# A change to a kernel

A Trainium2 kernel in raw Bass. Each change is traced through the code before it is run; then its result is given, and at the end why.

## The inputs

From the reference program:

~~~python
D_MODEL = 1024
BATCH = 1
SEQ = 512
DEPTH = 1
CHUNK = 64
Q_BLOCK = 128
TOKEN_BLOCK = 128
EPS = 1e-6
SB_HEADS = 8
SB_HEAD_DIM = 64
SB_WIDTH = SB_HEADS * SB_HEAD_DIM
MLA_HEADS = 8
MLA_NOPE_DIM = 64
MLA_ROPE_DIM = 32
MLA_QK_DIM = MLA_NOPE_DIM + MLA_ROPE_DIM
MLA_V_DIM = 64
MLA_Q_RANK = 384
MLA_KV_RANK = 256
MLA_WIDTH = MLA_HEADS * MLA_V_DIM
ROPE_THETA = 10000.0
MIX_WIDTH = SB_WIDTH + MLA_WIDTH
IN_SPLITS = (SB_WIDTH, 2 * SB_WIDTH, 3 * SB_WIDTH,
             3 * SB_WIDTH + MLA_Q_RANK,
             3 * SB_WIDTH + MLA_Q_RANK + MLA_KV_RANK)
IN_PROJ_WIDTH = 3 * SB_WIDTH + MLA_Q_RANK + MLA_KV_RANK + MLA_ROPE_DIM
PEER_HEADS = 8
PEER_N_KEYS = 128
PEER_N_EXPERTS = PEER_N_KEYS * PEER_N_KEYS
PEER_KEY_DIM = 256
PEER_HALF_DIM = PEER_KEY_DIM // 2
PEER_TOPK = 16
HEAD_DIM = 64
N_HEADS = D_MODEL // HEAD_DIM
ML_HEADS = N_HEADS // 4
FOX_HEADS = (N_HEADS - ML_HEADS) // 2
MOBA_HEADS = N_HEADS - ML_HEADS - FOX_HEADS
FOX_W = FOX_HEADS * HEAD_DIM
def setup_inputs(seed=0):
    out = dict(first_inputs(seed))
    for name, value in second_inputs(seed + 1).items():
        if name != "x":
            out[name + "_2"] = value
    return out
def setup_inputs(seed=0):
    import zlib
    import numpy as np
    out = dict(_drawn_inputs(seed))
    spreads = {}
    factors = {'attn_norm': 2.718,
     'cq_norm': 5.819,
     'ckv_norm': 3.772,
     'q_norm': 5.11,
     'k_norm': 5.144,
     'sb_out_norm': 5.322,
     'mla_out_norm': 5.332,
     'ffn_norm': 8.0,
     'peer_w_q': 5.248,
     'peer_sub_keys': 5.24,
     'peer_u': 5.77,
     'peer_v': 5.215,
     'b_ada_2': 7.261,
     'norm1_g_2': 8.0,
     'norm2_g_2': 22.819,
     'fox_f_bias_2': 25.389,
     'fox_q_g_2': 23.049,
     'fox_k_g_2': 25.532,
     'ml_conv_b_2': 64.0,
     'ml_i_bias_2': 64.0,
     'ml_f_bias_2': 43.493,
     'ml_h_g_2': 64.0,
     'moba_q_g_2': 24.601,
     'moba_k_g_2': 22.799,
     'ml_conv_w_2': 6.075}
    for name, (base, spread) in spreads.items():
        noise = np.random.default_rng([zlib.crc32(name.encode()), seed]).standard_normal(out[name].shape)
        drawn = base * np.exp(spread * noise) if base else spread * noise
        out[name] = __import__('jax').numpy.asarray(drawn.astype(out[name].dtype))
    for name, factor in factors.items():
        out[name] = (out[name] * factor).astype(out[name].dtype)
    return out
~~~

## The kernel

This version passes the check below. Parts that the changes do not touch are left out, as marked.

~~~python
from contextlib import ExitStack
import math
import numpy as np
import concourse.bass as bass
import concourse.mybir as mybir
F32 = mybir.dt.float32
F32R = mybir.dt.float32r
BF16 = mybir.dt.bfloat16
I32 = mybir.dt.int32
U32 = mybir.dt.uint32
ALU = mybir.AluOpType
ACT = mybir.ActivationFunctionType
# ... lines 13 to 15 left out
T = 512
TB = T // P
# ... lines 18 to 21 left out
SB_H, HD = 8, 64
# ... lines 23 to 29 left out
ML_H, FOX_H, MOBA_H = 4, 6, 6
SM_H = FOX_H + MOBA_H
# ... lines 32 to 43 left out
def program(nc, a, out):
    with ExitStack() as ctx:
# ... lines 46 to 50 left out
        def sem(name):
            return ctx.enter_context(nc.semaphore(name))
# ... lines 53 to 58 left out
        hT, hT_r = sb_twin("hT", [P, KD, T])
# ... lines 60 to 64 left out
        ones = sb("ones", [P, T])
# ... lines 66 to 71 left out
        GQ, GK = 2, 2 + SM_H
        gains = sb("gains", [P, GK + SM_H])
# ... lines 74 to 81 left out
        def view(start, *dims, of=None):
            n = math.prod(dims)
            assert start + n <= ARENA, (start, dims)
            ap = arena[:, start:start + n] if of is None else of[:, :]
            if len(dims) == 2:
                ap = ap.rearrange("p (a b) -> p a b", b=dims[1])
            if len(dims) == 3:
                ap = ap.rearrange("p (a b c) -> p a b c", b=dims[1], c=dims[2])
            return ap
# ... lines 91 to 125 left out
        def norm_T(tag, src, segments, dst, dstT, gain_cols=None, shift_cols=None, gain_row=None,
# ... lines 127 to 133 left out
            with nc.Block() as block:
# ... lines 135 to 143 left out
                def _(act):
# ... lines 145 to 157 left out
                    for k in range(kt):
                        act.wait_ge(turned, k + 1)
                        o, i = dstT[:, k, :], psum[k % 4][:, 0:nt * P]
                        if shift_cols is not None:
                            ins = nc.scalar.activation(o, i, ACT.Identity, scale=gain_cols(k), bias=shift_cols(k))
# ... lines 163 to 213 left out
        def attention(tag, kind, heads, K, scratch, stage, q_gain, k_gain, v, dst, mask, kbias=None,
# ... lines 215 to 217 left out
            qT, kT = view(s0 + 768, 512), view(s0 + 1280, 512)
# ... lines 219 to 236 left out
            with nc.Block() as block:
# ... lines 238 to 242 left out
                def _(pool):
                    nc.gpsimd.memset(qT[K:, :], 0.0)
                    pool.drain()
                    nc.gpsimd.memset(kT[K:, :], 0.0)
# ... lines 247 to 257 left out
                def _(pe):
# ... lines 259 to 270 left out
                    def score(h, tb):
                        n = width(tb)
                        pe.wait_ge(probs_ready, TB * h + tb + 1)
                        nc.tensor.matmul(s_ps[tb % AHEAD][:, 0:n], qT[:, tb * P:(tb + 1) * P], kT[:, 0:n],
# ... lines 275 to 346 left out
                def _(act):
# ... lines 348 to 364 left out
                    def block_of(h, tb):
                        n, b = width(tb), tb % AHEAD
                        s = s_ps[b][:, 0:n]
                        if kind == "softmax":
                            act.wait_ge(ready_for_exp, TB * h + tb + 1)
                            act.wait_ge(turned, TB * h + tb + 1)
                            nc.scalar.activation(probs[:, b, 0:n], s, ACT.Exp, bias=peak[:, tb:tb + 1],
                                                 accum_out=total[:, tb:tb + 1]).then_inc(probs_ready, 1)
                        elif kind == "mlstm":
                            act.wait_ge(scores, TB * h + tb + 1)
                            act.wait_ge(probs_ready, TB * h + tb + 1)
                            nc.scalar.activation(work[:, b, 0:n], decay_ps[b][:, 0:n], ACT.Exp,
                                                 bias=decay[1](tb, h)).then_inc(half, 1)
                        else:
# ... lines 379 to 384 left out
                            nc.scalar.activation(work[:, b, 0:n], work[:, b, 0:n], ACT.Ln,
                                                 bias=1.0).then_inc(half, 1)
# ... lines 387 to 425 left out
                def _(dve):
# ... lines 427 to 433 left out
                    def prepare(h):
                        if stage:
                            dve.wait_ge(k_turned, h + 1)
                            dve.wait_ge(scores, TB * h)
                            if k_gain is None:
                                nc.vector.tensor_copy(kT[0:K, :], k_ps[0:K, :]).then_inc(k_ready, 1)
                            elif kbias:
                                nc.vector.tensor_scalar(kT[0:K, :], k_ps[0:K, :], k_gain(h), None, ALU.mult)
                                nc.vector.tensor_copy(kT[K:K + 1, :], kbias(h)).then_inc(k_ready, 1)
                            else:
                                nc.vector.tensor_scalar(kT[0:K, :], k_ps[0:K, :], k_gain(h), None,
                                                        ALU.mult).then_inc(k_ready, 1)
                        else:
                            dve.wait_ge(scores, TB * h)
                            nc.vector.tensor_copy(kT[0:K, :], qk_T(h)[1]).then_inc(k_ready, 1)
# ... lines 449 to 530 left out
        GT = 2 * P
        U_RING, V_RING, DIAG, Q_T, SC = 0, R * D, 2 * R * D, 2 * R * D + R * P, 2 * R * D + R * P + 2 * GT
        W_Q = SC + 2 * PH * 2 * PN
# ... lines 534 to 574 left out
        with nc.Block() as block:
# ... lines 576 to 625 left out
            def _(pe):
# ... lines 627 to 629 left out
                for i in range(2):
                    nc.tensor.transpose(psum[0][0:SM_H, P + 8 + i:P + 9 + i], bias_row[0:1, i, 0:SM_H], ident[0:1, 0:1])
# ... lines 632 to 635 left out
            def _(dve):
# ... lines 637 to 664 left out
                nc.vector.tensor_copy(bias_cols[0:SM_H, :], psum[0][0:SM_H, P + 8:P + 10])
# ... lines 666 to 919 left out
        (pads_zeroed, q_turned, k_turned, q_ready, k_ready, scored, logged, ready_for_exp, probs_ready, turned, turned_out,
         summed, stored) = attention_sems
        counts_from_zero(attention_sems)
        UNITS = 4 * SB_H
        class Att:
            pass
        def att_places(group, gap, offsets, sb_kT, mla_kT, sb_qT, mla_qT, s_ps, t_ps, o_ps, k_ps, q_ps, scratch, shared):
# ... lines 927 to 929 left out
            p.kT, p.qT = (sb_kT, mla_kT), (sb_qT, mla_qT)
# ... lines 931 to 938 left out
        def due(p, slot, stage):
            at = slot - p.offsets[stage]
            u = at // p.gap
            return u + p.group * UNITS if at % p.gap == 0 and 0 <= u < UNITS else None
        def head_due(p, slot, lead):
            at = slot + lead
            n = at // (2 * p.gap)
            return n + p.group * UNITS // 2 if at % (2 * p.gap) == 0 and 0 <= n < UNITS // 2 else None
        def head_bufs(p, head):
            kind, h = head // SB_H % 2, head % SB_H
            n = len(p.kT[kind])
            return kind, h, n, p.qT[kind][head % n], p.kT[kind][head % n]
# ... lines 951 to 971 left out
        def copy_q(p, act, head):
# ... lines 973 to 976 left out
            after(act, scored, 2 * (head - n) + 2)
            nc.scalar.activation(qT[0:K, :], p.q_ps[0:K, 0:GT], ACT.Copy,
                                 scale=gains[0:K, 0:1] if kind else float(HD) ** -0.5).then_inc(q_ready, 1)
        def copy_k(p, dve, head):
            kind, h, n, _, kT = head_bufs(p, head)
# ... lines 982 to 984 left out
            after(dve, scored, 2 * (head - n) + 2)
            if kind:
                nc.vector.tensor_scalar(kT[0:K, :], p.k_ps[0:K, 0:p.n_max], gains[0:K, 1:2], None,
                                        ALU.mult).then_inc(k_ready, 1)
            else:
                nc.vector.tensor_copy(kT[0:K, :], p.k_ps[0:K, 0:p.n_max]).then_inc(k_ready, 1)
        def score(p, pe, u):
            kind, h, tb, n = unit_of(p, u)
            _, _, _, qT, kT = head_bufs(p, u // 2)
# ... lines 994 to 998 left out
            nc.tensor.matmul(s[:, 0:n], qT[:, u % 2 * P:(u % 2 + 1) * P], kT[:, 0:n], start=True, stop=False)
            nc.tensor.matmul(s[:, tb * P:n], ident_bf[:, :], (chunk_mask if kind else strict_mask)[:, :], start=False,
                             stop=True).then_inc(scored, 1)
        def log_one_plus(p, act, u):
# ... lines 1003 to 1006 left out
            act.wait_ge(scored, u + 1)
# ... lines 1008 to 1012 left out
            nc.scalar.activation(o, o, ACT.Ln, bias=1.0).then_inc(logged, 1)
        def before_exp(p, dve, u):
            kind, h, tb, n = unit_of(p, u)
            s = p.s_ps[u % len(p.s_ps)][:, 0:n]
            if kind:
                dve.wait_ge(scored, u + 1)
# ... lines 1019 to 1021 left out
            dve.wait_ge(logged, u // UNITS * (UNITS // 2) + u % UNITS + 1)
# ... lines 1023 to 1030 left out
        def exponents(p, act, u):
# ... lines 1032 to 1034 left out
            if kind:
                after(act, stored, u - 1)
                nc.scalar.activation(p.probs[:, 0:n], p.s_ps[u % len(p.s_ps)][:, 0:n], ACT.Exp, bias=peak[:, u % 2:u % 2 + 1],
# ... lines 1038 to 1040 left out
        def turn_probs(p, pe, u):
# ... lines 1042 to 1044 left out
            if p.shared and (u + 1) // 2 + 1 <= UNITS:
# ... lines 1046 to 1054 left out
        def sum_values(p, pe, u):
# ... lines 1056 to 1058 left out
            if p.shared and u // 2 + 2 <= UNITS:
# ... lines 1060 to 1086 left out
        A_SLOTS = range(-3, 2 * UNITS + 8)
# ... lines 1088 to 1238 left out
        BE = B0 + att_b.gap * UNITS + 4
# ... lines 1240 to 1284 left out
        conv_k = view(PROJ_SB + 5632, 2, T)
        log_f, m_i = view(PROJ_SB + 6656, T), view(PROJ_SB + 7168, T)
# ... lines 1287 to 1289 left out
        ss_2, ml_cols = view(SMALL2, 2, 2 * SM_H), view(SMALL2 + 48, 2, 2, ML_H)
# ... lines 1291 to 1295 left out
        class Gates:
            def __init__(self, at, n):
                self.pre, self.t = view(at, GT), view(at + GT, GT)
                self.cum, self.bias, self.top, self.floor = (view(at + 2 * GT + i * n, n) for i in range(4))
        gate_of = [Gates(W_Q, GT), Gates(18432, T)]
# ... lines 1301 to 1333 left out
        g2_pre, g2_log, g2_done, g2_floor = sem("g2_pre"), sem("g2_log"), sem("g2_done"), sem("g2_floor")
        g2_turned, cols_ready = sem("g2_turned"), sem("cols_ready")
        conv_loaded, conv_summed, conv_ready = sem("conv_loaded"), sem("conv_summed"), sem("conv_ready")
# ... lines 1337 to 1340 left out
        row_moved, ones_ready = sem("row_moved"), sem("ones_ready")
# ... lines 1342 to 1360 left out
        def load_w_out_a(sync, i):
            if i < 2:
                sync.wait_ge(in2_summed, 9 + i)
            else:
                sync.wait_ge(stored, 3 * UNITS)
# ... lines 1366 to 1372 left out
        def rms_square(act, g, i):
            act.drain()
            after(act, r2_summed, 2 * g + i)
            nc.scalar.activation(squares_of[g].rearrange("p n d -> p (n d)"), proj2_of[g][:, i, 0:SM_QK],
                                 ACT.Square).then_inc(r2_squared, 1)
        def rms_reduce(dve, g, i):
            dve.wait_ge(r2_squared, 2 * g + i + 1)
            ins = nc.vector.tensor_reduce(ss_2[:, i, :], squares_of[g], AX, ALU.add)
            if i == 1:
                dve.drain()
                both = ss_2.rearrange("p b n -> p (b n)")
                ins = nc.vector.tensor_scalar(both, both, 1.0 / HD, EPS, ALU.mult, ALU.add)
            ins.then_inc(r2_summed, 1)
# ... lines 1386 to 1391 left out
        def rms_scale(dve, g, i):
            dve.wait_ge(r2_ready, g + 1)
            heads = proj2_of[g][:, i, 0:SM_QK].rearrange("p (n d) -> p n d", d=HD)
            nc.vector.tensor_tensor(heads, heads, ss_2[:, i, :].unsqueeze(2).to_broadcast([P, 2 * SM_H, HD]),
                                    ALU.mult).then_inc(r2_scaled, 1)
        def gates_add(dve, g, ps):
            nc.vector.tensor_scalar(gate_of[g].pre[0:NG, :], ps[0:NG, 0:GT], gate_bias[0:NG, 0:1], None, ALU.add)
            nc.vector.tensor_scalar(m_i[MF:MF + ML_H, g * GT:(g + 1) * GT], ps[MF:MF + ML_H, GT:2 * GT],
                                    gate_bias[MF:MF + ML_H, 1:2], None, ALU.add).then_inc(g2_pre, 1)
        def gates_log(act, g):
            pre, t = gate_of[g].pre, gate_of[g].t
# ... lines 1403 to 1407 left out
            nc.scalar.activation(t[0:NG, :], t[0:NG, :], ACT.Ln, bias=1.0).then_inc(g2_log, 1)
        def gates_sum(dve, g):
            w, n, r = gate_of[g], (g + 1) * GT, slice(MF, MF + ML_H)
            dve.wait_ge(places_ready, g + 1)
            nc.vector.tensor_scalar(w.bias[0:SM_H, 0:n], w.bias[0:SM_H, 0:n], bias_cols[0:SM_H, 1:2], None, ALU.mult)
# ... lines 1413 to 1418 left out
            nc.vector.scalar_tensor_tensor(out=w.bias[0:SM_H, 0:n], in0=w.cum[0:SM_H, 0:n], scalar=bias_cols[0:SM_H, 0:1],
                                           in1=w.bias[0:SM_H, 0:n], op0=ALU.mult, op1=ALU.add)
            nc.vector.tensor_tensor(w.bias[r, 0:n], m_i[r, 0:n], w.cum[r, 0:n], ALU.subtract)
            dve.drain()
            nc.vector.tensor_tensor_scan(w.top[r, 0:n], w.bias[r, 0:n], w.bias[r, 0:n], 0.0, ALU.max, ALU.max)
# ... lines 1424 to 1426 left out
            nc.vector.tensor_scalar(w.top[r, 0:n], w.top[r, 0:n], -1.0, None, ALU.mult).then_inc(g2_done, 1)
        def gates_floor(act, g):
            o = gate_of[g].floor[MF:MF + ML_H, g * GT:(g + 1) * GT]
            act.wait_ge(g2_done, g + 1)
            nc.scalar.activation(o, o, ACT.Exp, scale=-1.0).then_inc(g2_floor, 1)
        def gates_turn(pe, g, ps):
            r = slice(MF, MF + ML_H)
            pe.wait_ge(g2_floor, g + 1)
            for i, rows_of in enumerate((gate_of[g].top, gate_of[g].floor)):
# ... lines 1436 to 1454 left out
        def silu(act, g):
# ... lines 1456 to 1461 left out
            nc.scalar.activation(conv_k[:, :, g * GT:(g + 1) * GT], conv_out_of[g][:, 2:4, :], ACT.Silu).then_inc(conv_ready, 1)
# ... lines 1463 to 1468 left out
        def gate_square(act, g):
            act.wait_ge(stored, (3 + g) * UNITS)
# ... lines 1471 to 1494 left out
        def o2_turn(pe, g, k):
            if k == 0:
                pe.wait_ge(stored, (3 + g) * UNITS)
# ... lines 1498 to 1509 left out
                                       start=(k == 0), stop=(k == KD - 1))
            if k == KD - 1:
                ins.then_inc(o2_summed, 1)
        def o2_add(dve, g, b, banks):
            tb = 2 * g + b
            dve.wait_ge(o2_summed, tb + 1)
            dve.wait_ge(g_copied, 1)
            for half in range(2):
                c = slice(half * 512, (half + 1) * 512)
                nc.vector.tensor_tensor(rows[:, tb, c], banks[half][:, :], gate_row[:, c], ALU.mult)
            dve.drain()
            nc.vector.tensor_tensor(x[:, tb, :], x[:, tb, :], rows[:, tb, :], ALU.add).then_inc(o2_added, 1)
        class Att2:
            pass
        def att2_places(g, gap, offsets, q_lead, s_ps, decay_ps, t_ps, o_ps, k_ps, q_ps, qT, kT, probs, probsT, work0, rows_in_k,
                        o_beside_s):
            p = Att2()
            p.o_beside_s = o_beside_s
            p.g, p.gap, p.offsets, p.q_lead, p.n_max = g, gap, offsets, q_lead, GT * (g + 1)
            p.s_ps, p.decay_ps, p.t_ps, p.o_ps, p.k_ps, p.q_ps = s_ps, decay_ps, t_ps, o_ps, k_ps, q_ps
            p.qT, p.kT, p.probs, p.probsT, p.work0, p.rows_in_k = qT, kT, probs, probsT, work0, rows_in_k
            p.U0, p.E0, p.H0, p.L0 = (2 + g) * UNITS, 2 * UNITS + 2 * SM_H * g, UNITS + SM_H * g, UNITS + 2 * ML_H * g
            return p
        def due2(p, slot, stage):
            at = slot - p.offsets[stage]
            return at // p.gap if at % p.gap == 0 and 0 <= at // p.gap < UNITS else None
        def head2_due(p, slot, lead):
            at = slot + lead
            return at // (2 * p.gap) if at % (2 * p.gap) == 0 and 0 <= at // (2 * p.gap) < SM_H else None
        def unit2(p, u):
            tb = 2 * p.g + u % 2
            return u // 2, tb, (tb + 1) * P, u // 2 >= SM_H
        def turn_head2(p, pe, h):
            if h == 0:
                pe.wait_ge(r2_scaled, 2 * p.g + 2)
            pe.wait_ge(q_ready, p.H0 + h)
            pe.wait_ge(k_ready, p.H0 + h)
            for b in range(2):
                ins = nc.tensor.transpose(p.q_ps[0:HD, b * P:(b + 1) * P], proj2_of[p.g][:, b, h * HD:(h + 1) * HD], ident[:, :])
            ins.then_inc(q_turned, 1)
            for tb in range(2 * p.g + 2):
                ins = nc.tensor.transpose(p.k_ps[0:HD, tb * P:(tb + 1) * P],
                                          proj2_of[tb // 2][:, tb % 2, SM_W + h * HD:SM_W + (h + 1) * HD], ident[:, :])
            ins.then_inc(k_turned, 1)
        def copy_q2(p, act, h):
            act.wait_ge(k_turned if p.o_beside_s else q_turned, p.H0 + h + 1)
            act.wait_ge(scored, p.U0 + 2 * (h - len(p.qT)) + 2 if h >= len(p.qT) else p.U0)
            nc.scalar.activation(p.qT[h % len(p.qT)][0:HD, :], p.q_ps[0:HD, 0:GT], ACT.Copy,
                                 scale=gains[0:HD, GQ + h:GQ + h + 1]).then_inc(q_ready, 1)
        def copy_k2(p, engine, scaled, h):
            engine.wait_ge(k_turned, p.H0 + h + 1)
            engine.wait_ge(scored, p.U0 + 2 * (h - len(p.kT)) + 2 if h >= len(p.kT) else p.U0)
            scaled(p.kT[h % len(p.kT)][0:HD, :], p.k_ps[0:HD, 0:p.n_max], gains[0:HD, GK + h:GK + h + 1]).then_inc(k_ready, 1)
        def scaled_dve(out, src, gain):
            return nc.vector.tensor_scalar(out, src, gain, None, ALU.mult)
        def scaled_act(out, src, gain):
            return nc.scalar.activation(out, src, ACT.Copy, scale=gain)
        def score2(p, pe, u):
            h, tb, n, ml = unit2(p, u)
            s = p.s_ps[u % 2][:, 0:n]
            t = slice(u % 2 * P, u % 2 * P + P)
            if u >= 2:
                if unit2(p, u - 2)[3]:
                    pe.wait_ge(ready_for_exp, p.U0 + u - 1)
                else:
                    pe.wait_ge(probs_ready, p.E0 + u - 1)
            if p.o_beside_s and u >= 3:
                pe.wait_ge(stored, p.U0 + u - 2)
            if ml:
                if p.o_beside_s and u > 2 * SM_H:
                    pe.wait_ge(logged, p.L0 + u - 2 * SM_H)
                if h == SM_H:
                    pe.wait_ge(conv_ready, p.g + 1)
                    pe.wait_ge(g2_done, p.g + 1)
                nc.tensor.matmul(s, conv_q_of[p.g][:, h - SM_H, t], conv_k[:, (h - SM_H) // 2, 0:n], start=True, stop=True)
                o, m = p.decay_ps[u % 2][:, 0:n], MF + h - SM_H
                nc.tensor.matmul(o, ident[:, m:m + 1].to_broadcast([P, P]), gate_of[p.g].bias[:, 0:n],
                                 start=True, stop=False)
            else:
                o = s
# ... lines 1590 to 1597 stand in the diff
                    if h == 0:
                        pe.wait_ge(g2_done, p.g + 1)
                    nc.tensor.matmul(s, p.qT[h % len(p.qT)][0:HD, t], p.kT[h % len(p.kT)][0:HD, 0:n], start=True, stop=False)
                    nc.tensor.matmul(s, ident[:, h:h + 1].to_broadcast([P, P]), gate_of[p.g].bias[:, 0:n],
                                     start=False, stop=False)
            nc.tensor.matmul(o[:, tb * P:n], ident_bf[:, :], causal_mask[:, :], start=False, stop=True).then_inc(scored, 1)
        def exp_decay2(p, act, u):
            h, tb, n, ml = unit2(p, u)
            if ml:
                act.wait_ge(scored, p.U0 + u + 1)
                act.wait_ge(ready_for_exp, p.U0 + u)
                act.wait_ge(cols_ready, p.g + 1)
                nc.scalar.activation(p.work0[:, 0:n], p.decay_ps[u % 2][:, 0:n], ACT.Exp,
                                     bias=ml_cols[:, 0, u % 2, h - SM_H:h - SM_H + 1]).then_inc(logged, 1)
        def before_exp2(p, dve, u):
            h, tb, n, ml = unit2(p, u)
            s = p.s_ps[u % 2][:, 0:n]
            if not ml:
                dve.wait_ge(scored, p.U0 + u + 1)
                dve.wait_ge(probs_ready, p.E0 + max(u - 1, 0))
                nc.vector.tensor_reduce(peak[:, u % 2:u % 2 + 1], s, AX, ALU.max, negate=True).then_inc(ready_for_exp, 1)
                return
            dve.wait_ge(logged, p.L0 + u - 2 * SM_H + 1)
            dve.wait_ge(turned, p.U0 + u - 1)
            nc.vector.scalar_tensor_tensor(out=p.probs[u % 2][:, 0:n], in0=s, scalar=HD ** -0.5, in1=p.work0[:, 0:n],
                                           op0=ALU.mult, op1=ALU.mult,
                                           accum_out=total2[:, u % 4:u % 4 + 1]).then_inc(ready_for_exp, 1)
        def exponents2(p, act, u):
            h, tb, n, ml = unit2(p, u)
            if not ml:
                act.wait_ge(ready_for_exp, p.U0 + u + 1)
                act.wait_ge(turned, p.U0 + max(u - 1, 0))
                act.wait_ge(stored, p.U0 + max(u - 3, 0))
                nc.scalar.activation(p.probs[u % 2][:, 0:n], p.s_ps[u % 2][:, 0:n], ACT.Exp, bias=peak[:, u % 2:u % 2 + 1],
                                     accum_out=total2[:, u % 4:u % 4 + 1]).then_inc(probs_ready, 1)
        def turn_probs2(p, pe, u):
            h, tb, n, ml = unit2(p, u)
            if ml:
                pe.wait_ge(ready_for_exp, p.U0 + u + 1)
            else:
                pe.wait_ge(probs_ready, p.E0 + u + 1)
            pe.wait_ge(turned_out, p.U0 + u)
            for j in range(tb + 1):
                ins = nc.tensor.transpose(p.t_ps[:, j * P:(j + 1) * P], p.probs[u % 2][:, j * P:(j + 1) * P], ident[:, :])
            ins.then_inc(turned, 1)
        def copy_probs2(p, engine, copy, u):
            h, tb, n, ml = unit2(p, u)
            engine.wait_ge(turned, p.U0 + u + 1)
            engine.wait_ge(summed, p.U0 + u)
            copy(p.probsT[:, 0:n], p.t_ps[:, 0:n]).then_inc(turned_out, 1)
        def sum_values2(p, pe, u):
            h, tb, n, ml = unit2(p, u)
            pe.wait_ge(turned_out, p.U0 + u + 1)
            pe.wait_ge(stored, p.U0 + u)
            if p.o_beside_s and u + 1 < UNITS:
                if unit2(p, u + 1)[3]:
                    pe.wait_ge(ready_for_exp, p.U0 + u + 2)
                else:
                    pe.wait_ge(probs_ready, p.E0 + u + 2)
            for j in range(tb + 1):
                v = (mvo_of[j // 2][:, j % 2, (h - SM_H) * HD:(h - SM_H + 1) * HD] if ml else
                     proj2_of[j // 2][:, j % 2, SM_QK + h * HD:SM_QK + (h + 1) * HD])
                ins = nc.tensor.matmul(p.o_ps[u % 2], p.probsT[:, j * P:(j + 1) * P], v, start=(j == 0), stop=(j == tb))
            ins.then_inc(summed, 1)
        def store_out2(p, dve, u):
            h, tb, n, ml = unit2(p, u)
            r, t = recip2[:, u % 4:u % 4 + 1], total2[:, u % 4:u % 4 + 1]
            dve.wait_ge(summed, p.U0 + u + 1)
            if ml:
                nc.vector.scalar_tensor_tensor(out=r, in0=t, scalar=-1.0, in1=ml_cols[:, 1, u % 2, h - SM_H:h - SM_H + 1],
                                               op0=ALU.mult, op1=ALU.max)
                dve.drain()
                nc.vector.tensor_tensor(t, t, r, ALU.max)
                dve.drain()
            nc.vector.reciprocal(r, t)
            dve.drain()
            nc.vector.tensor_scalar(rows[:, tb, h * HD:(h + 1) * HD], p.o_ps[u % 2], r, None, ALU.mult).then_inc(stored, 1)
        att2_a = att2_places(0, 3, (0, 1, 2, 3, 4, 5, 7, 8), 2, psum[4:6], [psum[7]] * 2, psum[6],
                             [psum[5][:, GT:GT + HD], psum[4][:, GT:GT + HD]], psum[7][:, GT:], psum[7],
                             [late[:, 1024:1280]], [late[:, 1280:1536]],
# ... lines 1678 to 1682 left out
        Y0 = U2 + 3 * UNITS + 6
# ... lines 1684 to 1755 left out
        def block2_act(act, slot):
# ... lines 1757 to 1771 left out
            if 7 <= slot < 7 + KD:
                k = slot - 7
                act.wait_ge(b_turned, 2 * KD + k + 1)
                nc.scalar.activation(hT_of[0][:, k, :], IN2_BANKS[k % 3][:, 0:GT], ACT.Identity, scale=mod_gain[:, k:k + 1],
                                     bias=mod[:, SH1 + k:SH1 + k + 1]).then_inc(b_copied, 1)
# ... lines 1777 to 1794 left out
            if slot == R0:
                act.wait_ge(q_summed, 4 * PH)
                rms_square(act, 0, 0)
            if slot == R0 + 2:
                rms_square(act, 0, 1)
# ... lines 1800 to 1824 left out
        def block2_dve(dve, slot):
# ... lines 1826 to 1832 left out
            if slot == R0 + 1:
                rms_reduce(dve, 0, 0)
            if slot == R0 + 3:
                rms_reduce(dve, 0, 1)
            if slot == R0 + 5:
                rms_scale(dve, 0, 0)
            if slot == R0 + 6:
                rms_scale(dve, 0, 1)
# ... lines 1841 to 1875 left out
        with nc.Block() as block:
            @block.sync
            def _(sync):
                for Q in range(1, PH + 1):
                    load_w_q(sync, Q)
                sync.wait_ge(stored, 2 * UNITS)
# ... lines 1882 to 1897 left out
            def _(pool):
# ... lines 1899 to 1905 left out
                for i in range(STEPS + 1):
                    for j in range(PK):
                        if i == 2 * PH + 5 and j == 0:
                            pool.wait_ge(q_copied, 2 * PH)
                            pool.wait_ge(sc_summed, 2 * PH)
                            nc.gpsimd.memset(gate_of[0].bias, 0.0)
                            pool.drain()
                            nc.gpsimd.iota(gate_of[0].bias[0:SM_H, :], [[1, GT]], base=0, channel_multiplier=0,
# ... lines 1914 to 1999 left out
            def _(act):
                def share_exp(s):
                    act.wait_ge(best_ready, s + 1)
                    nc.scalar.activation(best_exp, best, ACT.Exp, bias=best_neg, accum_out=best_sum).then_inc(exp_done, 1)
# ... lines 2004 to 2017 left out
                def in_background(slot):
# ... lines 2019 to 2026 left out
                    if slot in (BE, BE + 1):
                        tb = 2 + slot - BE
                        act.wait_ge(stored, 2 * UNITS)
# ... lines 2030 to 2195 left out
                                                ALU.add).then_inc(b_mean, 1)
                    if slot in (N4_0 + 3, N4_0 + 4):
                        tb = 2 + slot - N4_0 - 3
                        dve.wait_ge(b_rstd, 2)
                        nc.vector.scalar_tensor_tensor(out=rows[:, tb, :], in0=x[:, tb, :], scalar=rstd[:, 0, tb:tb + 1],
                                                       in1=ffn_gain[:, :], op0=ALU.mult, op1=ALU.mult).then_inc(b_normed, 1)
                for s in range(AHEAD):
                    for c in range(2):
                        choose_half(s, c)
                    choose_pairs(s)
                    choose_places(s)
                    choose_experts(s)
                for i in range(STEPS + 1):
                    s = i + AHEAD
                    for j in range(PK):
                        if i < STEPS:
                            dot(i, j)
                            if j == PK - 1:
                                dve.drain().then_inc(pre_ready, 1)
                        if i >= 1 and j == 0:
                            weigh(i - 1)
                        if i >= 1 and j in DVE_J:
                            add_value(i - 1, j)
                        if i >= PH + 1 and i % PH == 1 and j == 0:
                            add(i // PH - 1)
                        if s < STEPS:
                            if j in (0, 2):
                                choose_half(s, j // 2)
                            if j == 4:
                                choose_pairs(s)
                            if j == 6:
                                choose_places(s)
                            if j == 8:
                                choose_experts(s)
                        in_background(i * PK + j - B0)
                        block2_dve(dve, i * PK + j - C0)
                add(TB - 1)
        hT_r_late = hT_r[:, :, :].rearrange("p k t -> p (k t)")[:, 2048:4096].rearrange("p (k t) -> p k t", t=GT)
        def h_rows_b(k, b):
            return rows_r[:, 2 + b, k * P:(k + 1) * P], hT_r_late[:, k, b * P:(b + 1) * P]
        def h_all_b(k):
            return rows_r[:, 2:4, k * P:(k + 1) * P], hT_r_late[:, k, :].rearrange("p (b t) -> p b t", t=P)
        def split_h_b(dve, k):
            return split(dve, hT_of[1][:, k, :].rearrange("p (b t) -> p b t", t=P), *h_all_b(k))
        ORDER_B = [8, 9, 2, 3, 4, 5, 6, 7, 0, 1]
        GM = KD * (2 * NG + ML_W)
        raw_at, part_at = (X2, Y2), (0, 6144)
        w_high, w_low = ([{n: view_r(at + d, KD * n) for n in (384, ML_W, 2 * NG + ML_W)} for at in part_at] for d in (3072, 0))
        w_split, loaded_by = sem("w_2_split"), [16 * 5, 16 * 5]
        def width_b(i):
            return 2 * NG + ML_W if ORDER_B[i] == 8 else TILES_2[ORDER_B[i]][1]
        def raw_b(i):
            return view(raw_at[i % 2], KD * width_b(i))
        def parts_b(i, at, n):
            return [of[i % 2][width_b(i)][:, at:at + KD * n].rearrange("p (k n) -> p k n", n=n) for of in (w_high, w_low)]
        def load_b(sync, i):
            t = ORDER_B[i]
            if t == 8:
                sync.wait_ge(gates_zeroed, 3)
                w_g, w_mq = view(raw_at[0], KD, 2 * NG), view(raw_at[0] + KD * 2 * NG, KD, ML_W)
                for c0, n, at in ((FF0, FOX_H, 0), (MF0, ML_H, MF), (MI0, ML_H, NG + MF)):
                    sync.dma_start(w_g[:, :, at:at + n], w_in_2[:, :, c0:c0 + n]).then_inc(w_2_loaded[0], 16)
                sync.dma_start(w_mq, w_in_2[:, :, MQK0:MQK0 + ML_W]).then_inc(w_2_loaded[0], 16)
                return
            after(sync, w_split, i - 1)
            c0, n = TILES_2[t]
            sync.dma_start(raw_b(i).rearrange("p (k n) -> p k n", n=n), w_in_2[:, :, c0:c0 + n]).then_inc(w_2_loaded[i % 2], 16)
        def count_b(i):
            return loaded_by[i % 2] + 16 * (i // 2 + 1 + (3 if i % 2 == 0 else 0))
        def load_first_b(sync):
            for i in range(2):
                load_b(sync, i)
        def zero_gates(pool):
            nc.gpsimd.memset(view(raw_at[0], KD, 2 * NG), 0.0).then_inc(gates_zeroed, 1)
            nc.gpsimd.memset(gate_of[1].bias, 0.0)
            nc.gpsimd.memset(conv_q_of[1], 0.0).then_inc(conv_padded, 1)
            pool.drain()
            nc.gpsimd.iota(gate_of[1].bias[0:SM_H, :], [[1, T]], base=0, channel_multiplier=0,
                           allow_small_or_imprecise_dtypes=True).then_inc(places_ready, 1)
        norm_T("n5_", x, [(0, D)], rows, hT_of[1], gain_cols=lambda k: mod_gain[:, k:k + 1],
# ... lines 2276 to 2287 stand in the diff
            @block.tensor
            def _(pe):
                for i, t in enumerate(ORDER_B):
                    banks = psum[i % 4 * 2:i % 4 * 2 + 2]
                    pe.wait_ge(w_split, i + 1)
                    if i >= 4:
                        pe.wait_ge(in2_copied, S0 + i - 3)
                    at = KD * 2 * NG if t == 8 else 0
                    for j in range(2):
                        for k in range(KD):
                            if t == 8:
                                product(banks[0][0:NG, j * GT:(j + 1) * GT],
                                        [part[:, k, j * NG:(j + 1) * NG] for part in parts_b(i, 0, 2 * NG)], h_all_b(k),
                                        k == 0, k == KD - 1)
                    for j in range(2):
                        for k in range(KD):
                            if t >= 8:
                                ins = product(banks[9 - t][:, j * GT:(j + 1) * GT],
                                              [part[:, k, j * P:(j + 1) * P] for part in parts_b(i, at, ML_W)], h_all_b(k),
                                              k == 0, k == KD - 1)
                            else:
                                n = TILES_2[t][1]
                                ins = product(banks[j][:, 0:n], h_rows_b(k, j), [part[:, k, :] for part in parts_b(i, 0, n)],
                                              k == 0, k == KD - 1)
                    ins.then_inc(in2_summed, 1)
            @block.scalar
            def _(act):
                for i, t in enumerate(ORDER_B):
                    banks = psum[i % 4 * 2:i % 4 * 2 + 2]
                    act.wait_ge(in2_summed, S0 + i + 1)
                    if t < 8:
                        for b in range(2):
                            ins = nc.scalar.copy(proj2_dst(1, t)[:, b, :], banks[b][:, 0:TILES_2[t][1]])
                        ins.then_inc(in2_copied, 1)
                    else:
                        conv_load(act, 1, t - 8, banks[9 - t])
                        act.wait_ge(g2_pre, 2)
                        act.drain().then_inc(in2_copied, 1)
                    if i == 1:
                        gates_log(act, 1)
                    if i == 3:
                        gates_floor(act, 1)
                    if i == 4:
# ... lines 2331 to 2339 stand in the diff
            def _(dve):
                def split_b(i):
                    dve.wait_ge(w_2_loaded[i % 2], count_b(i))
                    if i >= 2:
                        dve.wait_ge(in2_summed, S0 + i - 1)
                    split(dve, raw_b(i), w_high[i % 2][width_b(i)], w_low[i % 2][width_b(i)]).then_inc(w_split, 1)
                nc.vector.tensor_copy(conv_in_of[1][:, :, 0:CONV - 1], conv_tail)
                for i in range(S0):
                    split_b(i)
                    if i == 2:
                        dve.wait_ge(in2_summed, S0 + 1)
                        gates_add(dve, 1, psum[0])
                        gates_sum(dve, 1)
                    if i == 3:
                        for j in range(2):
                            conv_sum(dve, 1, j)
# ... lines 2356 to 2369 stand in the diff
        B_SLOTS = range(-4, 2 * UNITS + 8)
# ... lines 2371 to 2382 stand in the diff
            @block.tensor
            def _(pe):
                gates_turn(pe, 1, psum[3])
                for slot in B_SLOTS:
                    if (u := due2(att2_b, slot, 6)) is not None:
                        if u == 0:
                            pe.wait_ge(cols_ready, 2)
                        sum_values2(att2_b, pe, u)
                    if (u := due2(att2_b, slot, 4)) is not None:
                        turn_probs2(att2_b, pe, u)
                    if (u := due2(att2_b, slot, 0)) is not None:
                        score2(att2_b, pe, u)
                    if (h := head2_due(att2_b, slot, 4)) is not None:
                        turn_head2(att2_b, pe, h)
            @block.scalar
            def _(act):
                for slot in B_SLOTS:
                    if (u := due2(att2_b, slot, 3)) is not None:
                        exponents2(att2_b, act, u)
                    if (u := due2(att2_b, slot, 1)) is not None:
                        exp_decay2(att2_b, act, u)
                    if (h := head2_due(att2_b, slot, 2)) is not None:
                        copy_q2(att2_b, act, h)
            @block.vector
            def _(dve):
                gates_cols(dve, 1, psum[3])
                for slot in B_SLOTS:
                    if (u := due2(att2_b, slot, 7)) is not None:
                        store_out2(att2_b, dve, u)
                    if (u := due2(att2_b, slot, 5)) is not None:
                        copy_probs2(att2_b, dve, nc.vector.tensor_copy, u)
                    if (u := due2(att2_b, slot, 2)) is not None:
                        before_exp2(att2_b, dve, u)
                    if (h := head2_due(att2_b, slot, 2)) is not None:
                        copy_k2(att2_b, dve, scaled_dve, h)
        with nc.Block() as block:
            @block.tensor
            def _(pe):
                def row_tile(k):
                    for b in range(2):
                        o2_step(pe, 1, b, k, psum[2 * b:2 * b + 2], w_out_b[0][:, k, :] if k < 6 else w_out_b[1][:, k - 6, :])
                pe.wait_ge(w_out_loaded, 96)
                for k in range(4):
                    o2_turn(pe, 1, k)
                for k in range(6):
                    pe.wait_ge(y2_copied, KD + k + 1)
                    row_tile(k)
                    if k + 4 < 6:
                        o2_turn(pe, 1, k + 4)
                for k in (6, 7):
                    o2_turn(pe, 1, k)
                for k in (6, 7):
                    pe.wait_ge(y2_copied, KD + k + 1)
                    row_tile(k)
            @block.scalar
            def _(act):
                gate_square(act, 1)
                for k in range(2):
                    o2_copy(act, 1, k)
                gate_rms(act, 1)
                for k in range(2, KD):
                    o2_copy(act, 1, k)
            @block.vector
            def _(dve):
                gate_reduce(dve, 1)
                gate_apply(dve, 1, ml_gain_b)
                for b in range(2):
                    o2_add(dve, 1, b, psum[2 * b:2 * b + 2])
        act_value = ones
        act_high, act_low = view_r(0, KF, T), view_r(KF * T, KF, T)
        GU = 2 * KF * T
        GU_SIZE = 2 * KD * P
        w_gu = [view(GU + i * GU_SIZE, KD * 2, P) for i in range(2)]
        w_gu_parts = [(view_r(GU + (2 + i) * GU_SIZE, KD * 2, P), view_r(GU + i * GU_SIZE, KD * 2, P)) for i in range(2)]
        DN_SLOTS = 4
        w_dn = view(GU + 4 * GU_SIZE, DN_SLOTS, D)
        w_dn_parts = view_r(GU, DN_SLOTS, D), view_r(GU + 4 * GU_SIZE, DN_SLOTS, D)
        silu_g = view(GU + 4 * GU_SIZE + DN_SLOTS * D, 2, T)
        gu_loaded, dn_loaded = [sem("gu_loaded0"), sem("gu_loaded1")], [sem(f"dn_loaded{i}") for i in range(DN_SLOTS)]
        gu_split, gu_summed, silu_ready, act_ready = sem("gu_split"), sem("gu_summed"), sem("silu_ready"), sem("act_ready")
        dn_split, dn_used, dn_added, stored_out = sem("dn_split"), sem("dn_used"), sem("dn_added"), sem("stored_out")
        act_f = view_r(GU + 4 * GU_SIZE + DN_SLOTS * D + 2 * T, 2, 2 * T).rearrange("p s (a t) -> p s a t", a=2)
# ... lines 2465 to 2605 left out
def kernel(**inputs):
# ... lines 2607 to 2616 left out
    out = nc.dram_tensor("out", (1, T, D), F32, kind="ExternalOutput").ap()
# ... lines 2618 to 2620 left out
~~~

## The check

Each version is built for the chip and then run in the instruction-level simulator with its race detector on. The run must end, and the outputs must be finite and agree with the reference within bounds. A version can fail by a data race, a semaphore race, a deadlock, NaN or inf, wrong values, a read of memory that it has not written, or a refusal by the build. The simulator fills memory that was never written with NaN and refuses most reads of bytes that still belong to an earlier tile. The race detector takes semaphore waits and drains, with what follows from them, as order. Queue order serves between TensorE's matmuls and transposes, except in the row-tile case below; on another engine it does not order a compute instruction's write after an earlier compute instruction's read, whatever the distance. It also counts as data races, when nothing orders them, two engines on one PSUM bank and 32-partition quadrant, reads included; two matmuls from different row tiles of one tiling mode into one bank and quadrant; and two Pool instructions in which different Q7 cores both read or both write the same 16 partitions, the cores being counted from each operand's start partition. A wait on an engine's compute instruction covers its earlier compute instructions. Most reads of SBUF or PSUM bytes last written under another tensor's name are refused, padding included.

## Change 1, to the kernel above

~~~diff
--- before.py
+++ after.py
@@ -1590,8 +1590,8 @@
                 pe.wait_ge(q_ready, p.H0 + h + 1)
                 pe.wait_ge(k_ready, p.H0 + h + 1)
                 if p.rows_in_k:
+                    pe.wait_ge(rows_moved[h % len(p.kT)], 16 * (h // len(p.kT) + 1))
                     if h == 0:
-                        pe.wait_ge(row_moved, 16 * SM_H)
                         pe.wait_ge(ones_ready, 1)
                     nc.tensor.matmul(s, p.qT[h % len(p.qT)][0:HD + 1, t], p.kT[h % len(p.kT)][0:HD + 1, 0:n], start=True, stop=False)
                 else:
@@ -2276,12 +2276,23 @@
                shift_cols=lambda k: mod[:, SH1 + k:SH1 + k + 1], loads=load_first_b, pool_part=zero_gates,
                parts=split_h_b, tbs=B_TBS)
         S0 = len(TILES_2)
-        kT_b, qT_b = view(0, SM_H, T), view(6144 + 2048, 2, GT)
+        KT_SLOTS = 4
+        rows_moved = [sem(f"row_moved{i}") for i in range(KT_SLOTS)]
+        kT_b, qT_b = view(20992, KT_SLOTS, T), view(6144 + 2048, 2, GT)
+        def move_row(sync, h):
+            if h < KT_SLOTS:
+                sync.wait_ge(conv_ready, 2)
+                sync.wait_ge(g2_done, 2)
+            else:
+                sync.wait_ge(scored, 3 * UNITS + 2 * (h - KT_SLOTS) + 2)
+            sync.dma_start(kT_b[HD:HD + 1, h % KT_SLOTS, :], gate_of[1].bias[h:h + 1, :]).then_inc(rows_moved[h % KT_SLOTS], 16)
         with nc.Block() as block:
             @block.sync
             def _(sync):
                 for i in range(2, S0):
                     load_b(sync, i)
+                for h in range(KT_SLOTS):
+                    move_row(sync, h)
             @block.gpsimd
             def _(pool):
                 nc.gpsimd.nop()
@@ -2331,9 +2342,9 @@
                         silu(act, 1)
                     if i == 5:
                         rms_square(act, 1, 0)
+                    if i == 6:
+                        rms_square(act, 1, 1)
                     if i == 7:
-                        rms_square(act, 1, 1)
-                    if i == 8:
                         rms_exp(act, 1)
                 gate_sig(act, 1)
             @block.vector
@@ -2356,14 +2367,12 @@
                     if i == 4:
                         for j in range(2, 4):
                             conv_sum(dve, 1, j)
-                    if i == 7:
-                        rms_reduce(dve, 1, 0)
-                    if i == 8:
-                        rms_reduce(dve, 1, 1)
-                for b in range(2):
-                    rms_scale(dve, 1, b)
+                    if i in (6, 7):
+                        rms_reduce(dve, 1, i - 6)
+                    if i in (8, 9):
+                        rms_scale(dve, 1, i - 8)
         att2_b = att2_places(1, 2, (0, 1, 2, 3, 4, 5, 6, 7), 2, psum[0:2], psum[6:8], psum[2], [psum[3][:, 0:HD]] * 2, psum[4], psum[5],
-                             [qT_b[:, i, :] for i in range(2)], [kT_b[:, h, :] for h in range(SM_H)],
+                             [qT_b[:, i, :] for i in range(2)], [kT_b[:, i, :] for i in range(KT_SLOTS)],
                              [view(6144 + i * T, T) for i in range(2)], view(6144 + 2 * T, T), view(6144 + 3 * T, T), True, False)
         w_out_b = [view(X2, 6, D), view(9216, 2, D)]
         ml_gain_b = view(9216 + 2 * D, ML_W)
@@ -2371,12 +2380,12 @@
         with nc.Block() as block:
             @block.sync
             def _(sync):
-                for h in range(SM_H):
-                    sync.dma_start(kT_b[HD:HD + 1, h, :], gate_of[1].bias[h:h + 1, :]).then_inc(row_moved, 16)
                 sync.dma_start(w_out_b[0][:, 0:3, :], w_out_all[:, 0:KFOX, :]).then_inc(w_out_loaded, 16)
                 sync.dma_start(w_out_b[0][:, 3:6, :], w_out_all[:, KFOX + KML:KD, :]).then_inc(w_out_loaded, 16)
                 sync.dma_start(w_out_b[1], w_out_all[:, KFOX:KFOX + KML, :]).then_inc(w_out_loaded, 16)
                 sync.dma_start(ml_gain_b, a["ml_h_g_2"].to_broadcast([P, ML_W])).then_inc(ml_gain_loaded, 16)
+                for h in range(KT_SLOTS, SM_H):
+                    move_row(sync, h)
             @block.gpsimd
             def _(pool):
                 nc.gpsimd.memset(qT_b[HD:HD + 1, :, :], 1.0).then_inc(ones_ready, 1)
~~~

### Trace

1. Hunks in order.
 - `score2`: the single `row_moved` wait at h = 0 becomes `rows_moved[h % 4]` at `16 * (h // 4 + 1)` for every unit that takes the `p.rows_in_k` branch.
 - Before the projection block: four new semaphores; `kT_b` moves from `view(0, SM_H, T)` to `view(20992, 4, T)`; `move_row` is defined.
 - Projection block, sync: four `move_row` calls follow the loads.
 - Projection block, ACT: `rms_square(act, 1, 1)` goes from i = 7 to 6, `rms_exp` from 8 to 7.
 - Projection block, DVE: reduces go from 7, 8 to 6, 7; scales go inside the loop at 8, 9.
 - `att2_b`: the kT list has four slots instead of 12.
 - Attention block, sync: 12 row DMAs leave; `move_row` for h = 4..11 follows the four weight loads.

2. Row waits. SM_H = 12, so slot s serves heads s, s+4, s+8 and its semaphore must pass 16, 32, 48. For h = 0 the wait is 16, for h = 5 it is 32 on slot 1, for h = 11 it is 48 on slot 3. Each DMA adds 16. Can two DMAs on one semaphore be in flight together? `move_row(4)` waits `scored >= 3 * UNITS + 2`. Unit 1 (head 0, second block) carries that increment on its last matmul, and PE has passed `rows_moved[0] >= 16` before it. The same holds for 8 after 4. The Trainium skill warns against intermediate values of a shared DMA count; here only one DMA per semaphore is outstanding, so each full multiple of 16 means one landed row.

3. Overwriting a slot. `att2_b` has g = 1, so `p.U0` is 3 * UNITS. Both `move_row(h)` and `copy_k2` wait for `scored` at U0 + 2(h-4) + 2, which is the end of head h-4's two units; the wait covers their earlier matmuls. The DMA writes partition 64 (`HD:HD + 1`) and DVE writes 0..63, so the two writers are disjoint. Head 4: 0..63 come from `copy_k2` with `k_ready`, row 64 from the DMA, and PE waits for both before reading `0:HD + 1`. All operand rows are written before the read.

4. Could the slots deadlock the attention block? `copy_k2` for h = 4 is due when slot + 2 = 16, slot 14. It needs unit 1, scored at slot 2. Head 11's copy, at slot 42, needs units up to 15, scored at slot 30. On sync, the weight loads carry no wait, then `move_row(4)` needs unit 1, which rests on row 0, issued one block earlier. Rows 4..11 are issued in the same order as heads are scored. No cycle.

5. Source of the rows. `move_row` reads `gate_of[1].bias[h]`. `gates_sum` finishes writing bias before its last instruction, the `tensor_scalar` on `w.top` with `then_inc(g2_done, 1)`; a wait on it covers earlier DVE writes. Value 2 is reached only after g = 1. Heads 4..11 read in the next block, while PE only reads the same bias. `Gates(18432, T)` spans pre 18432, t 18688, cum 18944, bias 19456, top 19968, floor 20480..20992. The new `kT_b` is 20992..23040, starting exactly past floor, so neither bias nor floor is overwritten.

6. Other buffers at 20992..23040. The part buffers begin at 0 and 6144 with offset 0 or 3072 and hold up to KD * 384 = 3072, so they end by 12288. The probability buffers occupy 6144..8192 and qT_b 8192..8704; `w_out_b[1]` occupies 9216..11264 and its gain follows. None meets 20992. X2 and Y2 are not printed, nor the places of `squares_of[1]`, `conv_in_of`, `conv_out_of`, `conv_q_of`, `proj2_of` and `mvo_of`. The early DMA therefore depends on the unprinted layout. The guard `conv_ready >= 2` comes from the last activation of `silu(act, 1)`, after which that activation's inputs and the sums before it are finished. It would not protect squares or `conv_q_of[1]` if they lay here. This remains open; no printed line shows such an overlap.

7. The moved row issue in time. Sync runs `load_b(2)`..`load_b(9)` first. `load_b(9)` waits `w_split >= 8`, after split 7. Then it waits `conv_ready`, from ACT i = 4, and `g2_done`, from DVE i = 2. Neither depends on later sync work, so no load is blocked behind a row.

8. RMS order, ACT. ORDER_B puts tiles 2, 3, 4, 5 at i = 2..5. The unchanged `rms_square(act, 1, 0)` at i = 5 already reads the same column range `0:SM_QK`, written there for both row blocks by `for b in range(2)`; the square of block 1 at i = 6 hence has its inputs. `act.drain()` orders them. Its squares buffer reuse waits on `after(act, r2_summed, 3)`, the reduce of (1, 0), which ordinary counting makes 2g + i.

9. Is there a cycle in the new RMS order? DVE i = 6 does split 6, then waits `r2_squared >= 3`, from ACT i = 5. That needs PE to finish tile index 5, whose split is done. ACT i = 6 waits PE index 6 (split 6 is done before the reduce) and then that reduce. DVE i = 7 splits 7 before waiting `r2_squared >= 4`, from ACT i = 6. ACT i = 7 needs PE index 7, which has its split, and `rms_exp` follows the second reduce; its wait lines are omitted. DVE i = 8 splits 8, then needs `r2_ready >= 2`, from ACT i = 7. PE index 8 needs `in2_copied >= S0 + 5`, already supplied by earlier ACT trips. The chain always moves to a lower index.

10. Scales inside the loop. ORDER_B has 10 entries and PE waits `w_split` up to 10, so S0 must be 10 and i = 8, 9 both occur. `rms_scale` writes the Q and K columns in place; ACT's squares read them earlier on the same engine than `rms_exp`, and `r2_ready` covers those reads and the copies. The tiles at i = 6..9 are not among those the squares at i = 5 needed, so ACT's later copies should go elsewhere. `ss_2` is written by the reduces and `rms_exp` before the scale reads it. In block B, `turn_head2` waits `r2_scaled >= 4`, still reached by two scales.

11. Legality. The DMA moves one contiguous row of 512 floats SBUF to SBUF; the matmul still takes K = 65 from partition 0. Width: `att2_b` has n_max 512, equal to one slot. Four new semaphores have names distinct from `row_moved`; the total against the Trainium skill's 256 cannot be formed.

12. Weighing. All printed counts, slot reuse and block orders close. The riskiest access is the early row DMA into 20992..23040 during the projection block; the printed neighbour ends exactly at 20992, and `sync.wait_ge(conv_ready, 2)` with `g2_done` orders it after the convolution and the gates. An unprinted buffer there that stays live past that point could make a data race or wrong values. The forecast is a pass, with that residue.

Verdict before the run: it passes the check (chance of passing: 73 in 100).

### Result

The version passed the check.

## Why change 1 passed

A near version failed with a semaphore race:

~~~text
SemaphoreRace: PE (I-17899) waits for semaphore $220 row_moved >= 16, which can be met by SP (I-17105) (incremented it to 16) and also by SP (I-17114) (incremented it to 64): on hardware the wait may pass after either.
~~~

From that version to this one:

~~~diff
--- before.py
+++ after.py
@@ -1591,5 +1591,5 @@
                 pe.wait_ge(k_ready, p.H0 + h + 1)
                 if p.rows_in_k:
-                    pe.wait_ge(row_moved, 16 * (h + 1))
+                    pe.wait_ge(rows_moved[h % len(p.kT)], 16 * (h // len(p.kT) + 1))
                     if h == 0:
                         pe.wait_ge(ones_ready, 1)
@@ -2278,4 +2278,5 @@
         S0 = len(TILES_2)
         KT_SLOTS = 4
+        rows_moved = [sem(f"row_moved{i}") for i in range(KT_SLOTS)]
         kT_b, qT_b = view(20992, KT_SLOTS, T), view(6144 + 2048, 2, GT)
         def move_row(sync, h):
@@ -2285,5 +2286,5 @@
             else:
                 sync.wait_ge(scored, 3 * UNITS + 2 * (h - KT_SLOTS) + 2)
-            sync.dma_start(kT_b[HD:HD + 1, h % KT_SLOTS, :], gate_of[1].bias[h:h + 1, :]).then_inc(row_moved, 16)
+            sync.dma_start(kT_b[HD:HD + 1, h % KT_SLOTS, :], gate_of[1].bias[h:h + 1, :]).then_inc(rows_moved[h % KT_SLOTS], 16)
         with nc.Block() as block:
             @block.sync
~~~

The easiest place to break is the count behind the row DMAs. `KT_SLOTS = 4` row DMAs are issued back to back in the projection block, each under the same two waits, so all four can be in flight together.

The near version put every one on `row_moved` and waited `16 * (h + 1)`. Its message says the wait for 16 can be met by SP's increment to 16 and also by the one to 64, the fourth DMA's total. The Trainium skill's DMA page gives the cause: up to 16 engines finish independently, so 16 arrivals on a shared semaphore may mix several DMAs, and head 0's row need not have landed.

This version uses `.then_inc(rows_moved[h % KT_SLOTS], 16)` with a wait of `16 * (h // len(p.kT) + 1)`. Slot 0 serves heads 0, 4, 8 at 16, 32, 48. Head 4's DMA is issued only after `sync.wait_ge(scored, 3 * UNITS + 2 * (h - KT_SLOTS) + 2)`, which follows head 0's matmuls, and PE reached those only past `rows_moved[0]` at 16. So each semaphore has one DMA outstanding, and a full multiple of 16 has one meaning. The same `scored` wait protects the slot's old row from being overwritten.

The trace in hindsight. The forecast was right. Step 2 decided it: one outstanding DMA per semaphore is what the near version lacked; it already held head 4's DMA behind head 0's score. Steps 3 to 5 close the slot reuse, the deadlock and the row source.

Step 6's bound on the part buffers holds: `part_at` is (0, 6144), the offsets are 3072 and 0, and 6144 + 3072 + 3072 = 12288.

Step 6 left the early write into 20992..23040 open because other buffers' places are left out; step 9 rested on the omitted waits of `rms_exp`. The pass settles both for the simulator, not on a chip.

To carry over. When several DMAs that can be in flight together are awaited one by one, check that each semaphore has at most one outstanding, and that the next DMA on it is ordered after the wait for the previous count or after the increments which that wait counts.
